# Retiming the expert row gather and the routed-row additions in the DVE/ACT/PE step loop of the sparse MoE path

A Trainium2 kernel in raw Bass, reviewed for correctness before it was run.

## The reference

~~~python
import math
import jax, jax.numpy as jnp
from jax import lax
import numpy as np
D_MODEL = 1024
BATCH = 1
SEQ = 512
DEPTH = 1
EPS = 1e-6
A_HEADS = 4
A_DK = 48
A_DV = 96
A_LOWRANK = 16
A_GATE_TAU = 16.0
A_CHUNK = 64
B_HEADS = 6
B_HEAD_DIM = 64
IDX_HEADS = 4
IDX_DIM = 32
B_TOPK_MAX = 256
B_QBLOCK = 32
C_HEADS = 6
C_HEAD_DIM = 64
C_PATTERNS = ((128, 1), (512, 4), (2048, 16))
C_QBLOCK = 128
D_WIDTH = 384
D_BLOCKS = 8
D_CONV = 4
D_C = 8.0
REL_BUCKETS = 32
REL_MAX_DIST = 2048
N_SOFTMAX_HEADS = B_HEADS + C_HEADS
N_BRANCH = 4
BRANCH_WIDTH = 384
MOE_GROUPS = 4
MOE_EXPERTS_PER_GROUP = 4
N_EXPERTS = MOE_GROUPS * MOE_EXPERTS_PER_GROUP
MOE_TOPK = 2
MOE_HIDDEN = 512
IN_SPLITS = (A_HEADS * A_DK, A_HEADS * A_DK, A_HEADS * A_DV, A_HEADS * A_DV, A_LOWRANK,
             B_HEADS * B_HEAD_DIM, B_HEADS * B_HEAD_DIM, B_HEADS * B_HEAD_DIM,
             IDX_HEADS * IDX_DIM, IDX_DIM, IDX_HEADS,
             C_HEADS * C_HEAD_DIM, C_HEADS * C_HEAD_DIM, C_HEADS * C_HEAD_DIM,
             D_WIDTH, D_WIDTH)
IN_TOTAL = sum(IN_SPLITS)
kernel_name = "hybrid_gla_dsa_dilated_rglru_hmoe"
def rms_norm(x, gain):
    xf = x.astype(jnp.float32)
    y = xf * lax.rsqrt(jnp.mean(xf * xf, axis=-1, keepdims=True) + EPS)
    return (y * gain.astype(jnp.float32)).astype(x.dtype)
def rel_bucket(dist):
    max_exact = REL_BUCKETS // 2
    n = jnp.maximum(dist, 0)
    nf = jnp.maximum(n, 1).astype(jnp.float32)
    large = max_exact + (jnp.log(nf / max_exact) / math.log(REL_MAX_DIST / max_exact)
                         * (REL_BUCKETS - max_exact)).astype(jnp.int32)
    large = jnp.minimum(large, REL_BUCKETS - 1)
    return jnp.where(n < max_exact, n, large)
def gla_mixer(q, k, v, g, a_lr, w_a2, b_a2, gain):
    f32 = jnp.float32
    bsz, T, _ = q.shape
    n = T // A_CHUNK
    log_a = jax.nn.log_sigmoid((a_lr @ w_a2 + b_a2).astype(f32)) / A_GATE_TAU
    shp_k = (bsz, n, A_CHUNK, A_HEADS, A_DK)
    qf = q.astype(f32).reshape(shp_k) * A_DK ** -0.5
    kf = k.astype(f32).reshape(shp_k)
    vf = v.astype(f32).reshape(bsz, n, A_CHUNK, A_HEADS, A_DV)
    b = jnp.cumsum(log_a.reshape(shp_k), axis=2)
    b_last = b[:, :, -1:]
    q_dec = qf * jnp.exp(b)
    k_dec = kf * jnp.exp(-b)
    k_end = kf * jnp.exp(b_last - b)
    causal = jnp.tril(jnp.ones((A_CHUNK, A_CHUNK), dtype=bool))
    att = jnp.where(causal, jnp.einsum('bnchk,bnshk->bnhcs', q_dec, k_dec), 0.0)
    o_intra = jnp.einsum('bnhcs,bnshv->bnchv', att, vf)
    u = jnp.einsum('bnshk,bnshv->bnhkv', k_end, vf)
    decay = jnp.exp(b_last[:, :, 0])
    def step(S, inp):
        d, uu = inp
        return d[..., None] * S + uu, S
    S0 = jnp.zeros((bsz, A_HEADS, A_DK, A_DV), f32)
    _, S_prev = lax.scan(step, S0, (jnp.moveaxis(decay, 1, 0), jnp.moveaxis(u, 1, 0)))
    S_prev = jnp.moveaxis(S_prev, 0, 1)
    o = o_intra + jnp.einsum('bnchk,bnhkv->bnchv', q_dec, S_prev)
    o = o.reshape(bsz, T, A_HEADS, A_DV)
    o = o * lax.rsqrt(jnp.mean(o * o, axis=-1, keepdims=True) + EPS)
    o = o * gain.astype(f32).reshape(A_HEADS, A_DV)
    o = o.reshape(bsz, T, A_HEADS * A_DV) * jax.nn.silu(g.astype(f32))
    return o.astype(q.dtype)
def dsa_mixer(q, k, v, iq, ik, iw, bias_tab):
    f32 = jnp.float32
    bsz, T, _ = q.shape
    k_sel = min(B_TOPK_MAX, T // 4)
    nb = T // B_QBLOCK
    iqf = iq.astype(f32).reshape(bsz, T, IDX_HEADS, IDX_DIM) * IDX_DIM ** -0.5
    ikf = ik.astype(f32)
    iwf = iw.astype(f32) * IDX_HEADS ** -0.5
    qh = q.astype(f32).reshape(bsz, T, B_HEADS, B_HEAD_DIM) * B_HEAD_DIM ** -0.5
    kh = k.reshape(bsz, T, B_HEADS, B_HEAD_DIM)
    vh = v.reshape(bsz, T, B_HEADS, B_HEAD_DIM)
    key_pos = jnp.arange(T)
    def block(i):
        start = i * B_QBLOCK
        q_pos = start + jnp.arange(B_QBLOCK)
        iq_b = lax.dynamic_slice_in_dim(iqf, start, B_QBLOCK, axis=1)
        iw_b = lax.dynamic_slice_in_dim(iwf, start, B_QBLOCK, axis=1)
        q_b = lax.dynamic_slice_in_dim(qh, start, B_QBLOCK, axis=1)
        s = jax.nn.relu(jnp.einsum('bqhd,bsd->bqhs', iq_b, ikf))
        score = jnp.einsum('bqh,bqhs->bqs', iw_b, s)
        score = jnp.where(key_pos[None, :] <= q_pos[:, None], score, -jnp.inf)
        _, idx = lax.top_k(score, k_sel)
        valid = idx <= q_pos[None, :, None]
        k_g = jax.vmap(lambda kk, ii: kk[ii])(kh, idx).astype(f32)
        v_g = jax.vmap(lambda vv, ii: vv[ii])(vh, idx).astype(f32)
        logits = jnp.einsum('bqhd,bqkhd->bqhk', q_b, k_g)
        bias = bias_tab[rel_bucket(q_pos[None, :, None] - idx)].astype(f32)
        logits = logits + jnp.moveaxis(bias, -1, 2)
        logits = jnp.where(valid[:, :, None, :], logits, -jnp.inf)
        p = jax.nn.softmax(logits, axis=-1)
        return jnp.einsum('bqhk,bqkhd->bqhd', p, v_g).astype(q.dtype)
    out = lax.map(block, jnp.arange(nb))
    return jnp.moveaxis(out, 0, 1).reshape(bsz, T, B_HEADS * B_HEAD_DIM)
def _dilated_window(qh, kh, vh, window, dil, bias_tab):
    bsz, T, H, Dh = qh.shape
    n = T // dil
    span = window // dil
    c = math.gcd(C_QBLOCK, n)
    nb = n // c
    def to_sub(t):
        return t.reshape(bsz, n, dil, H, Dh).transpose(0, 2, 1, 3, 4).reshape(bsz * dil, n, H, Dh)
    pad = ((0, 0), (span, 0), (0, 0), (0, 0))
    qs = to_sub(qh).reshape(bsz * dil, nb, c, H, Dh)
    ks = jnp.pad(to_sub(kh), pad)
    vs = jnp.pad(to_sub(vh), pad)
    kidx = (jnp.arange(nb) * c)[:, None] + jnp.arange(c + span)[None, :]
    kb = ks[:, kidx]
    vb = vs[:, kidx]
    rel = jnp.arange(c)[:, None] - jnp.arange(c + span)[None, :] + span
    kpos = kidx - span
    valid = ((rel >= 0) & (rel <= span))[None] & (kpos >= 0)[:, None, :]
    bias = jnp.transpose(bias_tab[rel_bucket(rel * dil)].astype(jnp.float32), (2, 0, 1))
    logits = jnp.einsum('bnqhd,bnkhd->bnhqk', qs, kb) + bias[None, None]
    logits = jnp.where(valid[None, :, None], logits, -jnp.inf)
    m = jnp.max(logits, axis=-1, keepdims=True)
    p = jnp.exp(logits - m)
    l = jnp.sum(p, axis=-1, keepdims=True)
    o = jnp.einsum('bnhqk,bnkhd->bnqhd', p / l, vb)
    lse = (m + jnp.log(l))[..., 0]
    o = o.reshape(bsz, dil, n, H, Dh).transpose(0, 2, 1, 3, 4).reshape(bsz, T, H, Dh)
    lse = lse.transpose(0, 1, 3, 2).reshape(bsz, dil, n, H).transpose(0, 2, 1, 3).reshape(bsz, T, H)
    return o, lse
def dilated_mixer(q, k, v, bias_tab):
    f32 = jnp.float32
    bsz, T, _ = q.shape
    qh = q.astype(f32).reshape(bsz, T, C_HEADS, C_HEAD_DIM) * C_HEAD_DIM ** -0.5
    kh = k.astype(f32).reshape(bsz, T, C_HEADS, C_HEAD_DIM)
    vh = v.astype(f32).reshape(bsz, T, C_HEADS, C_HEAD_DIM)
    outs, lses = [], []
    for window, dil in C_PATTERNS:
        o, lse = _dilated_window(qh, kh, vh, window, dil, bias_tab)
        outs.append(o)
        lses.append(lse)
    w = jax.nn.softmax(jnp.stack(lses, axis=0), axis=0)
    o = jnp.einsum('pbth,pbthd->bthd', w, jnp.stack(outs, axis=0))
    return o.reshape(bsz, T, C_HEADS * C_HEAD_DIM).astype(q.dtype)
def rglru_mixer(y_in, x_in, conv_w, conv_b, w_r, b_r, w_i, b_i, lam):
    f32 = jnp.float32
    bsz, T, W = x_in.shape
    xc = lax.conv_general_dilated(x_in.astype(f32), conv_w.astype(f32)[:, None, :],
                                  window_strides=(1,), padding=[(D_CONV - 1, 0)],
                                  dimension_numbers=('NWC', 'WIO', 'NWC'),
                                  feature_group_count=W) + conv_b.astype(f32)
    xb = xc.reshape(bsz, T, D_BLOCKS, W // D_BLOCKS)
    r = jax.nn.sigmoid(jnp.einsum('btnc,ncd->btnd', xb, w_r.astype(f32)).reshape(bsz, T, W) + b_r.astype(f32))
    i = jax.nn.sigmoid(jnp.einsum('btnc,ncd->btnd', xb, w_i.astype(f32)).reshape(bsz, T, W) + b_i.astype(f32))
    log_a = -D_C * r * jax.nn.softplus(-lam.astype(f32))
    a = jnp.exp(log_a)
    u = jnp.sqrt(-jnp.expm1(2.0 * log_a)) * (i * xc)
    def combine(left, right):
        a1, b1 = left
        a2, b2 = right
        return a1 * a2, a2 * b1 + b2
    _, h = lax.associative_scan(combine, (a, u), axis=1)
    return (jax.nn.gelu(y_in.astype(f32)) * h).astype(x_in.dtype)
def mixer_block(xn, w_in, a_w2, a_b2, a_gain, conv_w, conv_b, lru_wr, lru_br, lru_wi, lru_bi,
                lru_lambda, w_gate, b_gate, w_branch, w_out, rel_bias):
    proj = xn @ w_in
    offsets = np.cumsum(IN_SPLITS)[:-1].tolist()
    (aq, ak, av, ag, alr, bq, bk, bv, iq, ik, iw, cq, ck, cv, dy, dx) = jnp.split(proj, offsets, axis=-1)
    o_a = gla_mixer(aq, ak, av, ag, alr, a_w2, a_b2, a_gain)
    o_b = dsa_mixer(bq, bk, bv, iq, ik, iw, rel_bias[:, :B_HEADS])
    o_c = dilated_mixer(cq, ck, cv, rel_bias[:, B_HEADS:])
    o_d = rglru_mixer(dy, dx, conv_w, conv_b, lru_wr, lru_br, lru_wi, lru_bi, lru_lambda)
    merged = None
    for gi, ob in enumerate((o_a, o_b, o_c, o_d)):
        gate = jax.nn.sigmoid(xn @ w_gate[gi] + b_gate[gi])
        term = gate * (ob @ w_branch[gi])
        merged = term if merged is None else merged + term
    return merged @ w_out
def hier_moe(x, w_rg, b_rg, w_re, b_re, w_g, w_u, w_d):
    f32 = jnp.float32
    bsz, T, Dm = x.shape
    xt = x.reshape(-1, Dm)
    g_logits = (xt @ w_rg).astype(f32) + b_rg.astype(f32)
    g_prob = jax.nn.softmax(g_logits, axis=-1)
    g_sel = jnp.argmax(g_logits, axis=-1)
    g_w = jnp.take_along_axis(g_prob, g_sel[:, None], axis=-1)
    e_logits = ((xt @ w_re).astype(f32) + b_re.astype(f32)).reshape(-1, MOE_GROUPS, MOE_EXPERTS_PER_GROUP)
    e_in = jnp.take_along_axis(e_logits, g_sel[:, None, None], axis=1)[:, 0]
    top_v, top_i = lax.top_k(e_in, MOE_TOPK)
    top_w = jax.nn.softmax(top_v, axis=-1) * g_w
    expert_id = g_sel[:, None] * MOE_EXPERTS_PER_GROUP + top_i
    gates = jnp.sum(jax.nn.one_hot(expert_id, N_EXPERTS, dtype=f32) * top_w[..., None], axis=1)
    out = jnp.zeros(xt.shape, f32)
    for e in range(N_EXPERTS):
        h = jax.nn.silu(xt @ w_g[e]) * (xt @ w_u[e])
        out = out + gates[:, e:e + 1] * (h @ w_d[e]).astype(f32)
    return out.astype(x.dtype).reshape(bsz, T, Dm)
def setup_inputs(seed: int = 0) -> dict:
    key = jax.random.key(seed)
    ks = jax.random.split(key, 32)
    f32 = jnp.float32
    def nrm(k, shape, fan_in, scale=1.0):
        return jax.random.normal(k, shape, f32) * (scale * fan_in ** -0.5)
    def small(k, shape, s):
        return jax.random.normal(k, shape, f32) * s
    bw = D_WIDTH // D_BLOCKS
    u = jax.random.uniform(ks[11], (DEPTH, D_WIDTH), f32, 0.9, 0.999)
    a0 = u ** (1.0 / D_C)
    return {
        "x": jax.random.normal(ks[0], (BATCH, SEQ, D_MODEL), f32),
        "w_in": nrm(ks[1], (DEPTH, D_MODEL, IN_TOTAL), D_MODEL),
        "a_w2": nrm(ks[2], (DEPTH, A_LOWRANK, A_HEADS * A_DK), A_LOWRANK),
        "a_b2": small(ks[3], (DEPTH, A_HEADS * A_DK), 0.1),
        "a_gain": 1.0 + small(ks[4], (DEPTH, A_HEADS * A_DV), 0.02),
        "conv_w": nrm(ks[5], (DEPTH, D_CONV, D_WIDTH), D_CONV),
        "conv_b": small(ks[6], (DEPTH, D_WIDTH), 0.01),
        "lru_wr": nrm(ks[7], (DEPTH, D_BLOCKS, bw, bw), bw),
        "lru_br": small(ks[8], (DEPTH, D_WIDTH), 0.1),
        "lru_wi": nrm(ks[9], (DEPTH, D_BLOCKS, bw, bw), bw),
        "lru_bi": small(ks[10], (DEPTH, D_WIDTH), 0.1),
        "lru_lambda": jnp.log(a0) - jnp.log1p(-a0),
        "w_gate": nrm(ks[12], (DEPTH, N_BRANCH, D_MODEL, D_MODEL), D_MODEL),
        "b_gate": small(ks[13], (DEPTH, N_BRANCH, D_MODEL), 0.02),
        "w_branch": nrm(ks[14], (DEPTH, N_BRANCH, BRANCH_WIDTH, D_MODEL), BRANCH_WIDTH),
        "w_out": nrm(ks[15], (DEPTH, D_MODEL, D_MODEL), D_MODEL, 0.5),
        "rel_bias": small(ks[16], (REL_BUCKETS, N_SOFTMAX_HEADS), 0.1),
        "norm1": 1.0 + small(ks[17], (DEPTH, D_MODEL), 0.02),
        "norm2": 1.0 + small(ks[18], (DEPTH, D_MODEL), 0.02),
        "norm_f": 1.0 + small(ks[19], (D_MODEL,), 0.02),
        "moe_wrg": nrm(ks[20], (DEPTH, D_MODEL, MOE_GROUPS), D_MODEL),
        "moe_brg": small(ks[21], (DEPTH, MOE_GROUPS), 0.01),
        "moe_wre": nrm(ks[22], (DEPTH, D_MODEL, N_EXPERTS), D_MODEL),
        "moe_bre": small(ks[23], (DEPTH, N_EXPERTS), 0.01),
        "moe_wg": nrm(ks[24], (DEPTH, N_EXPERTS, D_MODEL, MOE_HIDDEN), D_MODEL),
        "moe_wu": nrm(ks[25], (DEPTH, N_EXPERTS, D_MODEL, MOE_HIDDEN), D_MODEL),
        "moe_wd": nrm(ks[26], (DEPTH, N_EXPERTS, MOE_HIDDEN, D_MODEL), MOE_HIDDEN),
    }
def reference(x, w_in, a_w2, a_b2, a_gain, conv_w, conv_b, lru_wr, lru_br, lru_wi, lru_bi,
              lru_lambda, w_gate, b_gate, w_branch, w_out, rel_bias, norm1, norm2, norm_f,
              moe_wrg, moe_brg, moe_wre, moe_bre, moe_wg, moe_wu, moe_wd):
    h = x
    for l in range(DEPTH):
        xn = rms_norm(h, norm1[l])
        h = h + mixer_block(xn, w_in[l], a_w2[l], a_b2[l], a_gain[l], conv_w[l], conv_b[l],
                            lru_wr[l], lru_br[l], lru_wi[l], lru_bi[l], lru_lambda[l],
                            w_gate[l], b_gate[l], w_branch[l], w_out[l], rel_bias)
        h = h + hier_moe(rms_norm(h, norm2[l]), moe_wrg[l], moe_brg[l], moe_wre[l], moe_bre[l],
                         moe_wg[l], moe_wu[l], moe_wd[l])
    return rms_norm(h, norm_f)
_drawn_inputs = setup_inputs
def setup_inputs(seed=0):
    import zlib
    import numpy as np
    out = dict(_drawn_inputs(seed))
    spreads = {}
    factors = {'a_b2': 2.934,
     'a_gain': 12.741,
     'conv_b': 3.941,
     'lru_br': 5.238,
     'lru_bi': 3.815,
     'b_gate': 8.0,
     'rel_bias': 3.636,
     'norm1': 2.795,
     'norm_f': 8.028,
     'moe_brg': 63.928,
     'moe_bre': 52.154,
     'norm2': 6.333}
    for name, (base, spread) in spreads.items():
        noise = np.random.default_rng([zlib.crc32(name.encode()), seed]).standard_normal(out[name].shape)
        drawn = base * np.exp(spread * noise) if base else spread * noise
        out[name] = __import__('jax').numpy.asarray(drawn.astype(out[name].dtype))
    for name, factor in factors.items():
        out[name] = (out[name] * factor).astype(out[name].dtype)
    return out
~~~

## The kernel before

This version passed the check below.

Parts that the change does not touch are left out, as marked.

~~~python
import math
from contextlib import ExitStack
import numpy as np
import concourse.bass as bass
from concourse import mybir
F32 = mybir.dt.float32
F16 = mybir.dt.float16
U32 = mybir.dt.uint32
I32 = mybir.dt.int32
ALU = mybir.AluOpType
ACT = mybir.ActivationFunctionType
AX = mybir.AxisListType
P = 128
T = 512
NT = T // P
D = 1024
KD = D // P
EPS = 1e-6
A_HEADS, A_DK, A_DV, A_RANK, A_TAU, A_CHUNK = 4, 48, 96, 16, 16.0, 64
NCH = T // A_CHUNK
HEADS, HD = 6, 64
IDX_HEADS, IDX_DIM = 4, 32
TOPK = 128
PATTERNS = ((128, 1), (512, 4), (2048, 16))
W = 384
KW = W // P
LRU_BLOCKS = 8
LRU_C = 8.0
BUCKETS, MAX_DIST = 32, 2048
NBR = 4
GROUPS, EPG = 4, 4
NE = GROUPS * EPG
HID = 512
KH = HID // P
CAP = 96
CHUNK = 2048
WSCALE = 64.0
HSCALE = 1.0 / 16
W16 = 1024.0
LAST = 2
AHEAD = 4
FIRST = 5
LOOK = 5
PRE = 1
LISTS = 448
SPLIT_AT = {1: (0,), 2: (1,), 3: (2,), 5: (3, 4)}
NOWHERE = 2 * T
SKEW = 16
STEP = P // SKEW
BIG = -1e30
TAKEN = -3e38
GELU_C = math.sqrt(2.0 / math.pi)
SPLITS = (("aq", 192), ("ak", 192), ("av", 384), ("ag", 384), ("alr", 16), ("bq", 384), ("bk", 384), ("bv", 384),
# ... lines 54 to 59 left out
PROJ = (("iq", "T"), ("aq0", "pack"), ("aq1", "ikpack"), ("dx", "T"), ("dy", "T"), ("ak", "pad"), ("av", "R"),
        ("ag", "R"), ("bq", "T"), ("bk", "T"), ("bv", "R"), ("cq", "T"), ("ck", "T"), ("cv", "R"))
WIDTH = dict(SPLITS)
CHUNKS, CEND = [], {}
for _n, _kind in PROJ:
# ... lines 65 to 68 left out
    else:
        _w = WIDTH[_n]
        CHUNKS += [(_kind, "w_in", COL0[_n] + _i, min(P, _w)) for _i in range(0, _w, P)]
    CEND[_n] = len(CHUNKS)
EARLY_M = 2
for _m in range(EARLY_M):
    CHUNKS += [("gate", _b, _m * P, P) for _b in range(NBR)]
CEND["early"] = len(CHUNKS)
PAIRS = [(_m, _b) for _b in (2, 0) for _m in range(EARLY_M)] + [(_m, _b) for _m in range(EARLY_M, KD) for _b in (0, 2)]
PAIR0 = {}
for _m, _b in PAIRS:
    PAIR0[_m, _b] = len(CHUNKS)
    if _m >= EARLY_M:
        CHUNKS += [("gate", _b, _m * P, P), ("gate", _b + 1, _m * P, P)]
    CHUNKS += [("branch", _b, _m * P, P)]
TERMS = [(_m, _b + _j) for _m, _b in PAIRS for _j in range(2)]
SUMMED = [max(_i for _i, (_m, _) in enumerate(TERMS) if _m == _k) + 1 for _k in range(KD)]
CEND["merge"] = len(CHUNKS)
CHUNKS += [("out", "w_out", _m * P, P) for _m in range(KD)]
NC_ = len(CHUNKS)
CS, CW, CLEN = 4, 5, KD * P
MAIN = (("iq", 1), ("aq0", 1), ("aq1", 1), ("dx", 3), ("dy", 3), ("ak", 2), ("av", 3),
        ("ag", 3), ("bq", 3), ("bk", 3), ("bv", 3), ("cq", 3), ("ck", 3), ("cv", 3), ("oTa", 3),
        ("early", NBR * EARLY_M), ("oTc", 3), ("gate", NBR * (KD - EARLY_M)), ("hgT", 8), ("x2T", 8))
MEND = {}
# ... lines 94 to 111 left out
STEPS = []
for _e in range(NE + 1):
    if _e < NE:
        STEPS += [("g", _e, 0), ("g", _e, 1), ("u", _e, 0), ("u", _e, 1)]
    if _e >= 1:
        STEPS += [("d", _e - 1, 0), ("d", _e - 1, 1)]
ROUTED = NE - LAST
_at = STEPS.index(("u", ROUTED, 0))
STEPS[_at:_at + 4] = STEPS[_at + 2:_at + 4] + STEPS[_at:_at + 2]
CUT = STEPS.index(("d", NE - 1, 0))
def steps_to(kind, e):
    return STEPS.index((kind, e, 1)) + 1
def rel_bucket(dist):
    exact = BUCKETS // 2
    if dist < exact:
        return dist
    big = exact + int(np.float32(np.log(np.float32(dist) / np.float32(exact)) / np.float32(math.log(MAX_DIST / exact))
                                 * np.float32(BUCKETS - exact)))
    return min(big, BUCKETS - 1)
NCST = 3 * P + 40
PACKED = {"pack": (("alr", A_RANK), ("iw", IDX_HEADS)), "ikpack": (("ik", IDX_DIM),)}
# ... lines 133 to 166 left out
def build(nc, d, out):
    ctx = ExitStack()
    with ctx:
        sems = {}
        def S(name):
            if name not in sems:
                sems[name] = ctx.enter_context(nc.semaphore(name))
            return sems[name]
        arena = ctx.enter_context(nc.sbuf_tensor("arena", [P, 49292], F32))
        def view(at, *shape):
            n = int(np.prod(shape))
            v = arena[:, at:at + n]
            if len(shape) == 2:
                v = v.rearrange("p (a b) -> p a b", b=shape[1])
            elif len(shape) == 3:
                v = v.rearrange("p (a b c) -> p a b c", b=shape[1], c=shape[2])
            return v
# ... lines 184 to 188 left out
        XS = 13312
# ... lines 190 to 194 left out
        QKB = 17408
        bd = view(QKB, 2, KW, W)
        def two_halves(at, a, b):
            n = a * b // 2
            return [view(at + j * n, a, b // 2).bitcast(F16) for j in range(2)]
        bqT, bkT = two_halves(QKB, KW, T), two_halves(QKB + 1536, KW, T)
        CVR = 20480
        xc, tr, ti, sq_ = (view(CVR + 1536 * i, KW, T) for i in range(4))
        bv, cqT = two_halves(CVR, NT, W), two_halves(CVR + 1536, KW, T)
        ckT, cv = two_halves(CVR + 3072, KW, T), two_halves(CVR + 4608, NT, W)
        hres = view(CVR, NT, D)
        AR = 26624
        aqT, akT, av, ag = view(AR, 2, T), view(AR + 1024, 2, T), view(AR + 2048, NT, W), view(AR + 3584, NT, W)
        DR = 31744
        dxp = view(DR, KW, T + 3)
        dyT = view(DR + 1548, KW, T)
        iqT, ikT, alrT = view(DR + 3084, T), view(DR + 3596, T), view(DR + 4108, T)
        iwT = alrT[64:64 + IDX_HEADS, :]
        OT = (DR + 1548, AR, AR + 1536, 36364)
        oTh = [view(a, KW, T // 2).bitcast(F16) for a in OT]
        oTl = [view(a + 768, KW, T // 2).bitcast(F16) for a in OT]
        SEL0 = 37900
        sel = [None, view(SEL0, 256), view(SEL0 + 256, 384), view(SEL0 + 640, 512)]
        rel = view(39052, 2, T)
        gate_t = view(39052, 2, T)
        GR = 40076
        zb, na, b16, eb, kd, ek = (view(GR + 1024 * i, 2, T) for i in range(6))
        seg = arena[:, GR + 5120:GR + 6144]
        diag = view(GR, NT, P)
        attm = view(GR + 6144, 2, 4, P)
        St = view(GR + 7168, 2, NCH + 1, A_DV)
        bias = view(GR, 2 * HEADS, T)
        lg = [view(a, T) for a in (GR + 6144, GR + 6656, 39052)]
        pr = [view(a, T) for a in (GR + 7168, GR + 7680, 39052 + T)]
        PT = (GR + 8192, GR + 8704, AR + 3072)
        pT_hi = [view(a, T // 2).bitcast(F16) for a in PT]
        pT_lo = [view(a + T // 2, T // 2).bitcast(F16) for a in PT]
        merged = view(GR, KD, T)
        mh, ml = view(XS, KD, T // 2).bitcast(F16), view(XS + 2048, KD, T // 2).bitcast(F16)
        gterm = view(SEL0, T)
        gate_early = [view(a + T * i, T) for a, n in ((DR, 3), (34828, 3), (XS + 3072, 2)) for i in range(n)]
        hg = view(9216, NT, D)
        hgT_f = view(28672, 2, T)
        sq_dump = view(DR, NT, P)
        EW = [24576, 36864]
        wg = [view(a, KD, HID) for a in EW]
        wu = [view(a + 4096, KD, HID) for a in EW]
        wd = [view(a + 8192, KH, D) for a in EW]
        hT = view(0, KH, T)
        sg = view(2048, 2, T)
        onorm = view(4096, NT, D)
        STAGE = [17408, 24576, 29696, 44172, 46220, 26624, 33292, 35340, 4096, 6144, 11264]
        SPLIT = [(40076, 41100), (42124, 43148), (37388, 38412), (0, 1024), (2048, 3072), (28672, 31744)]
        EARLY, READY = 5, 10
        NS, NW = len(STAGE), len(SPLIT)
        SLOT = [*range(READY), *range(FIRST), READY]
        for _c in range(len(SLOT), len(STEPS)):
            SLOT.append(SLOT[_c - NS])
        def landed(c):
            return 16 * SLOT[:c + 1].count(SLOT[c])
        def splits_ahead(c):
            return max((i + 1 for i in range(c) if SLOT[i] == SLOT[c]), default=0)
        stage = [arena[:, STAGE[i]:STAGE[i] + CHUNK] for i in SLOT]
        w_hi = [arena[:, a:a + CHUNK // 2].bitcast(F16) for a, _ in SPLIT]
        w_lo = [arena[:, a:a + CHUNK // 2].bitcast(F16) for _, a in SPLIT]
        gain2 = arena[:, 48268:48268 + D]
        x2 = [view(XS + 2048 * j, NT, D // 2).bitcast(F16) for j in range(2)]
        def token_half(v):
            return v.bitcast(F16).rearrange("p (k c) -> p k c", c=CAP)
        sgr, hid = view(48268, KH * CAP), view(48268 + 384, KH * CAP)
        onehot_T = [arena[:, a:a + 256].bitcast(F16) for a in (48268 + 768, 8192 + 768)]
        yout = [arena[:, 9216 + D * i:9216 + D * (i + 1)] for i in range(2)]
        hgT = [[view(19456 + 512 * i + 256 * j, KH * CAP // 2).bitcast(F16) for j in range(2)] for i in range(2)]
        yg = [view(STAGE[SLOT[len(STEPS) - NS + t]], 2, D) for t in range(NT)]
        nf, nf_dense = arena[:, 2048:2048 + D], arena[:, 8192:8192 + D]
        y16 = [[arena[:, 9216 + D * i + 512 * j:9216 + D * i + 512 * (j + 1)].bitcast(F16) for j in range(2)] for i in range(2)]
        tok_iota = arena[:, 32768:32768 + T]
        def sb(name, shape):
            return ctx.enter_context(nc.sbuf_tensor(name, shape, F32))
        cst = sb("cst", [P, NCST])
        tokid, beaten_by, place_below = cst[:, 3 * P:3 * P + 4], cst[:, 3 * P + 4:3 * P + 20], cst[:, 3 * P + 20:3 * P + 40]
        spread = view(OT[3], P)
        cst16 = ctx.enter_context(nc.sbuf_tensor("cst16", [P, 2 * P + CAP], F16))
        earlier, allones, places16 = cst16[:, 0:P], cst16[:, P:2 * P], cst16[:, 2 * P:]
        ident, glamask, future = cst[:, 0:P], cst[:, P:2 * P], cst[:, 2 * P:3 * P]
        btab = arena[0:BUCKETS + 2, CVR + 4608:CVR + 4608 + T + P]
        bias_rows = arena[0:2 * HEADS, CVR + 5248:CVR + 5248 + T + P]
        relb = sb("relb", [BUCKETS + 2, 2 * HEADS])
        NROW = 74
        rows = sb("rows", [NROW, P])
        cols = sb("cols", [P, NROW])
        c_norm1, c_norm2, c_bgate = cols[:, 0:8], cols[:, 8:16], cols[:, 16:48]
        c_convw, c_convb, c_br, c_bi, c_lam, c_b2 = (cols[:, 48:60], cols[:, 60:63], cols[:, 63:66], cols[:, 66:69],
                                                     cols[:, 69:72], cols[:, 72:74])
        n1rows = arena[0:KD, GR + 6144:GR + 6144 + P]
        n1cols = sb("n1cols", [P, KD])
        half = sb("half", [P, 38])
        sp = sb("sp", [P, 8, 3])
        ones = sb("ones", [P, 1])
        eps = sb("eps", [P, 1])
        stat = sb("stat", [P, 4, NT])
        wa2 = sb("wa2", [A_RANK, 4 * 64])
        gain = sb("gain", [P, W])
        iw = sb("iw", [P, NT, IDX_HEADS])
        m8 = sb("m8", [P, 8])
        nmx = sb("nmx", [P, 4])
        lsum = sb("lsum", [P, 2, HEADS])
        rl = sb("rl", [P, 2, HEADS])
        ostat = sb("ostat", [P, NT * A_HEADS])
        wr = sb("wr", [P, KD, GROUPS + NE])
        rbias = sb("rbias", [P, GROUPS + NE])
        rt = sb("rt", [P, 16, NT, 4])
        gates = sb("gates", [P, NT, NE])
        rlog = sb("rlog", [P, NT, GROUPS + NE])
        beat = sb("beat", [P, 2, NT * (GROUPS + 1), EPG * EPG])
        beat_flat = beat[:, :, :, :].rearrange("p a b c -> p (a b c)")
        xgT = [[token_half(view(8192 + 384 * j, KD * CAP // 2)) for j in range(2)],
               [token_half(beat_flat[:, 0:KD * CAP // 2]), token_half(view(39436, KD * CAP // 2))]]
        onehot = [v.rearrange("p (t c) -> p t c", c=P) for v in (arena[:, 39820:39820 + NT * P // 2].bitcast(F16),
                                                                 beat_flat[:, 384:384 + NT * P // 2].bitcast(F16))]
        def x_at(c):
            kind, e, hf = STEPS[c]
            if e < NE - 1 and (kind, hf) in (("g", 1), ("u", 0)):
                return e + 1, 1 - hf
            return None
        place = sb("place", [P, 3, NT, GROUPS + 1, EPG])
        etop = sb("etop", [P, 2, NT, NE])
        ssq = sb("ssq", [P, NT, KD])
        sel16 = ctx.enter_context(nc.sbuf_tensor("sel16", [P, NT, NE], F16))
        selj = sb("selj", [P, 2, NT, NE])
        rank = ctx.enter_context(nc.sbuf_tensor("rank", [P, NT, NE], F16))
        total = sb("total", [P, 2])
        wsel = sb("wsel", [P, 2, NT])
        told = ctx.enter_context(nc.sbuf_tensor("told", [P, NT, 4, NE], F16))
        slotv = sb("slotv", [P, LAST])
        slotw = sb("slotw", [P, LAST])
        row_of = ctx.enter_context(nc.sbuf_tensor("row_of", [P, NE], U32))
        fits = ctx.enter_context(nc.sbuf_tensor("fits", [1, 1], I32))
        ps = [ctx.enter_context(nc.psum_tensor(f"bank{i}", [P, 512], F32)) for i in range(8)]
        main, aux, lgb = ps[0:2], ps[2:4], ps[4:6]
        oa_bank = ((ps[6], ps[7]), (ps[4], ps[5]))
        sum_bank = ((ps[2], ps[3]), (ps[6], ps[7]), (ps[4], ps[5]), (ps[0], ps[1]))
        scratch, y_rows = d["bias_scratch"], d["y_rows"]
        def y_bank(e):
            return ps[0:2] if e == NE - 1 else ps[4:6]
        MIXW = 20 + 1 + 1
        block = ctx.enter_context(nc.Block())
        def onehot_views(e):
            return (onehot[e % 2][:, :, 0:CAP], places16.unsqueeze(1).to_broadcast([P, NT, CAP]),
                    rank[:, :, e].unsqueeze(2).to_broadcast([P, NT, CAP]))
        def row_bank(part, e, j):
            return ps[6 + part] if e or not j else ps[2 + part]
        def landed_count(c):
            return 16 * sum({"branch": 2, "pack": 3, "ikpack": 2}.get(CHUNKS[j][0], 1) for j in range(c % CS, c + 1, CS))
        PACK0 = KD * 2 * A_DK
        def pad_columns(half_):
            return half_.rearrange("p (k a c) -> p k a c", a=2, c=64)
        def halves_of(j):
            g, c = divmod(j - MEND["ag"], KW)
            dst = (bqT, bkT, bv, cqT, ckT, cv)[g]
            scale = (HD ** -0.5 if g in (0, 3) else 1.0) / WSCALE
            if g in (2, 5):
                return [v[:, :, c * P:(c + 1) * P] for v in dst], scale, lambda b: b[:, :].rearrange("p (t c) -> p t c", c=P)
            return [v[:, c, :] for v in dst], scale, lambda b: b[:, :]
        def split_views(c, halves):
            kind, _, _, width = CHUNKS[c]
            dst, src = halves[c % CW], cstage[c % CS]
            if kind in ("pad", "pack", "ikpack"):
                return (dst.rearrange("p (a c) -> p a c", c=64)[:, :, 64 - A_DK:64],
                        src[:, 0:KD * width].rearrange("p (a c) -> p a c", c=A_DK))
            n = 2 * KW * P if kind == "branch" else KD * width
            return dst[:, 0:n], src[:, 0:n]
        def packed_views(c, halves):
            dst, src = pad_columns(halves[c % CW]), cstage[c % CS]
            if CHUNKS[c][0] == "ikpack":
                return ((dst[:, :, :, 0:IDX_DIM // 2], src[:, PACK0:PACK0 + KD * IDX_DIM]
                         .rearrange("p (k a n) -> p k a n", a=2, n=IDX_DIM // 2)),)
            iw0 = PACK0 + KD * A_RANK
            return ((dst[:, :, 0, 0:A_RANK], src[:, PACK0:iw0].rearrange("p (k n) -> p k n", n=A_RANK)),
                    (dst[:, :, 1, 0:IDX_HEADS], src[:, iw0:iw0 + KD * IDX_HEADS].rearrange("p (k n) -> p k n", n=IDX_HEADS)))
        @block.sync
        def _(sp_):
            for t in range(NT):
                sp_.dma_start(xs[:, t, :], d["x"][0, t * P:(t + 1) * P, :]).then_inc(S(f"tokens_in{t}"), 16)
            def mixer_load(c):
                kind, name, col, width = CHUNKS[c]
                if c >= CS:
                    sp_.wait_ge(S("c_split"), c - CS + 1)
                landed, slot = S(f"c_landed{c % CS}"), cstage[c % CS]
                if kind == "branch":
                    for j in range(2):
                        src = d["w_branch"][0, name + j].rearrange("(k p) n -> p k n", p=P)[:, :, col:col + width]
                        sp_.dma_start(slot[:, j * KW * P:(j + 1) * KW * P].rearrange("p (k n) -> p k n", n=P), src
                                      ).then_inc(landed, 16)
                    return
                src = d["w_gate"][0, name] if kind == "gate" else d[name][0]
                if kind in PACKED:
                    at = PACK0
                    for n, w in PACKED[kind]:
                        sp_.dma_start(slot[:, at:at + KD * w].rearrange("p (k n) -> p k n", n=w),
                                      src.rearrange("(k p) n -> p k n", p=P)[:, :, COL0[n]:COL0[n] + w]).then_inc(landed, 16)
                        at += KD * w
                sp_.dma_start(slot[:, 0:KD * width].rearrange("p (k n) -> p k n", n=width),
                              src.rearrange("(k p) n -> p k n", p=P)[:, :, col:col + width]).then_inc(landed, 16)
            def stage_load(c):
                kind, e, hf = STEPS[c]
                k = 2 if kind == "d" else 4
                src = d["moe_w" + kind][0, e][k * P * hf:k * P * (hf + 1), :]
                src = src.rearrange("(k p) n -> p k n", k=k) if kind == "d" else src.rearrange("(p k) n -> p k n", k=k)
                sp_.dma_start(stage[c].rearrange("p (k n) -> p k n", k=k), src).then_inc(S(f"stage_landed{SLOT[c]}"), 16)
            for c in range(NC_):
                if c == CEND["early"] + 9:
                    sp_.wait_ge(S("o_done"), 2 * NT)
                    sp_.dma_start(hres, d["x"][0].rearrange("(t p) n -> p t n", p=P)).then_inc(S("xres_landed"), 16)
                    for e in range(EARLY):
                        stage_load(e)
                if CEND["cv"] + AHEAD <= c < CEND["cv"] + 2 * AHEAD:
                    i = c - CEND["cv"] - AHEAD
                    nothing = bass.AP(d["c_tab"].tensor, d["c_tab"].offset + (BUCKETS + 2) * (T + P), [(0, 2 * P), (1, D)])
                    sp_.dma_start(y_rows[2 * P * i:2 * P * (i + 1), :], nothing).then_inc(S(f"tokens_in{i}"), 16)
                mixer_load(c)
            sp_.wait_ge(S("merge_done"), 4 * KD)
            for c in range(EARLY, READY - 2):
                stage_load(c)
            for c in range(READY, READY + FIRST):
                sp_.wait_ge(S("split_done"), splits_ahead(c))
                stage_load(c)
            sp_.wait_ge(S("out_full"), KD)
            for c in range(READY - 2, READY):
                stage_load(c)
            sp_.wait_ge(S("path_known"), 1)
            fit = sp_.value_load(fits[:, :], min_val=0, max_val=1)
            with sp_.If(fit):
                for c in range(READY + FIRST, len(STEPS)):
                    if splits_ahead(c):
                        sp_.wait_ge(S("split_done"), splits_ahead(c))
                    else:
                        sp_.wait_ge(S("x2l_ready"), NT)
                    stage_load(c)
                for i in range(2):
                    sp_.wait_ge(S(f"y_stored{i}"), 16 * (ROUTED // 2))
                for t in range(NT):
                    sp_.wait_ge(S("split_done"), len(STEPS) - NS + t + 1)
                    sp_.dma_start(yg[t], y_rows.rearrange("(j t p) n -> t p j n", j=2, p=P)[t]
                                  ).then_inc(S(f"tokens_in{t}"), 16)
# ... lines 440 to 515 left out
        def _(act):
# ... lines 517 to 553 left out
            for name, n in (("norm2", 8), ("b_gate", 32), ("conv_w", 12), ("conv_b", 3), ("lru_br", 3),
                            ("lru_bi", 3), ("lru_lambda", 3)):
                src = d[name][0]
                if len(src.shape) == 2:
                    src = src.rearrange("a b -> (a b)")
                act.dma_start(rows[at:at + n, :], src.rearrange("(a b) -> a b", b=P)).then_inc(S("rows_landed"), 16)
# ... lines 560 to 804 left out
            with act.If(fit):
# ... lines 806 to 818 left out
                link(act.activation(stat[:, 2, 0:1], ones[:, 0:1], ACT.Silu))
                for c, (kind, e, hf) in enumerate(STEPS):
                    if FIRST + PRE <= c + LOOK < CUT:
                        split(c + LOOK)
# ... lines 823 to 829 left out
                    if c and x_at(c - 1):
                        x_hi(*x_at(c - 1))
                        x_lo(*x_at(c - 1))
                    if STEPS[c - 1][0] == "u" and STEPS[c - 1][2] and STEPS[c - 1][1] < NE - 1:
                        eh = STEPS[c - 1][1]
                        act.wait_ge(S("h_ready"), eh + 1)
                        if eh >= 2:
# ... lines 837 to 872 left out
        def _(pe):
# ... lines 874 to 1183 left out
            with pe.If(fit):
# ... lines 1185 to 1240 left out
                first_gate()
                for c, (kind, e, hf) in enumerate(STEPS):
                    if c < 2:
                        if x_at(c):
# ... lines 1245 to 1344 left out
        def _(dve):
# ... lines 1346 to 1360 left out
            def flat(v):
                s = v.shape
                if len(s) == 3:
                    return v.rearrange("p a b -> p (a b)")
                return v
# ... lines 1366 to 1709 left out
            x2_lo(0)
            dve.wait_ge(S("rank_full"), 1)
            link(dve.tensor_copy(flat(rank[:, :, :]), ps[5][:, 0:NT * NE]))
            sig("onehot_ready", tt(*onehot_views(0), ALU.is_equal))
            dve.wait_ge(S("rank_full"), 2)
            link(dve.tensor_reduce(total[:, 0:1], ps[4][:, 0:NE], axis=AX.X, op=ALU.max))
            sig("path_known", ts(fits[:, :], total[0:1, 0:1], float(CAP), None, ALU.is_le))
            for t in range(1, NT):
                x2_lo(t)
            def choices():
                link(ts(place[:, 2, :, :, :], place[:, 0, :, :, :], 0.5, None, ALU.is_lt))
                link(tt(selj[:, 0, :, :].rearrange("p t (g e) -> p t g e", e=EPG), place[:, 2, :, 1:, :], group, ALU.mult))
                link(tt(selj[:, 1, :, :], sel16[:, :, :], selj[:, 0, :, :], ALU.subtract))
                for j in range(2):
                    link(tt(etop[:, j, :, :], elog, selj[:, j, :, :], ALU.mult))
                    link(dve.tensor_reduce(R1(7, j), etop[:, j, :, :], axis=AX.X, op=ALU.add))
                sig("rt_diff", tt(R1(8), R1(7, 1), R1(7, 0), ALU.subtract))
            w1, w2 = wsel[:, 0, :].unsqueeze(2), wsel[:, 1, :].unsqueeze(2)
            def weights():
                dve.wait_ge(S("rt_exp"), 2)
                link(dve.tensor_reduce(R1(11), R(2), axis=AX.X, op=ALU.add))
                link(dve.reciprocal(R1(11), R1(11)))
                link(ts(R1(12), R1(9), 1.0, None, ALU.add))
                link(dve.reciprocal(R1(12), R1(12)))
                link(tt(w1, R1(12), R1(11), ALU.mult))
                link(tt(w2, w1, R1(9), ALU.mult))
            def ending(add_experts, nf):
                def normed(t):
                    dve.wait_ge(S("rms_ready"), 4 + t)
                    link(dve.reciprocal(stat[:, 3, t:t + 1], stat[:, 2, t:t + 1]))
                    if t == 0:
                        dve.wait_ge(S("nf_landed"), 16)
                    sig("y_done", stt(onorm[:, t, :], hres[:, t, :], stat[:, 3, t:t + 1], nf, ALU.mult, ALU.mult))
                for t in range(NT + 1):
                    if t < NT:
                        add_experts(t)
                    if t >= 1:
                        normed(t - 1)
            fit = dve.value_load(fits[:, :], min_val=0, max_val=1)
            before = dict(state["sig"])
            with dve.If(fit):
                new_chain("dve_step_body", before)
                def first_lo(j):
                    dve.wait_ge(S("xgT_lo_full"), j + 1)
                    tell("first_lo", dve.tensor_copy(xgT[0][1][:, 4 * j:4 * j + 4, :].rearrange("p a b -> p (a b)"),
                                                     row_bank(1, 0, j)[:, 0:4 * CAP]))
                def h_lo(e):
                    dve.wait_ge(S("hhi_done"), e + 1)
                    tell("hlo_done", tt(hgT[e % 2][1], hid, hgT[e % 2][0], ALU.subtract))
                def add_rows(t):
                    dve.wait_ge(S(f"tokens_in{t}"), 48)
                    for j in range(2):
                        link(stt(hres[:, t, :], yg[t][:, j, :], wsel[:, j, t:t + 1], hres[:, t, :], ALU.mult, ALU.add))
                def y_lo(e):
                    for j in range(2):
                        dve.wait_ge(S("y_out"), 2 * e + j + 1)
                        tell("ylo_done", stt(y16[e % 2][1][0:CAP, 512 * j:512 * (j + 1)], y_bank(e)[j][0:CAP, :],
                                            slotw[0:CAP, e - ROUTED:e - ROUTED + 1], y16[e % 2][0][0:CAP, 512 * j:512 * (j + 1)],
                                            ALU.mult, ALU.subtract))
                def tell_rows():
                    sig("told_ready", stt(told[:, :, 0, :], selj[:, 1, :, :], float(T), told[:, :, 1, :], ALU.mult, ALU.add))
                def tell_weights():
                    for j, w in enumerate((w1, w2)):
                        link(tt(selj[:, j, :, :], selj[:, j, :, :], w.to_broadcast([P, NT, NE]), ALU.mult))
                    link(tt(gates[:, :, :], selj[:, 0, :, :], selj[:, 1, :, :], ALU.add))
                    link(ts(gates[:, :, :], gates[:, :, :], W16, None, ALU.mult))
                    link(dve.tensor_copy(told[:, :, 2, :], gates[:, :, :]))
                    sig("told_ready", tt(told[:, :, 3, :], gates[:, :, :], told[:, :, 2, :], ALU.subtract))
                def read_list(e):
                    dve.wait_ge(S("xlo_done"), 2 * e)
                    first = 0 if e == 1 else e
                    got = ps[7][0:CAP, LISTS:LISTS + 4 * NE].rearrange("p (e a) -> p a e", a=4)
                    if e >= ROUTED:
                        i = e - ROUTED
                        w_ = slotw[0:CAP, i:i + 1]
                        link(dve.tensor_copy(w_, got[:, 2, e:e + 1]))
                        link(tt(w_, w_, got[:, 3, e:e + 1], ALU.add))
                        link(ts(w_, w_, 1.0 / (HSCALE * W16 * (WSCALE if i < LAST - 1 else 1.0)), None, ALU.mult))
                        link(ts(slotv[0:CAP, i:i + 1], got[:, 1, e:e + 1], float(NOWHERE), None, ALU.add))
                    sig("token_read", ts(row_of[0:CAP, first:e + 1], got[:, 0, first:e + 1], float(NOWHERE), None, ALU.add))
                def next_onehot(e):
                    if e >= 2:
                        dve.wait_ge(S("xgT_lo_full"), max(2 * e - 2, 4))
                    tell("onehot_ready", tt(*onehot_views(e), ALU.is_equal))
                link(dve.memset(onehot[1][:, :, CAP:], 0.0))
                next_onehot(1)
                choices()
                tell_rows()
                for j in range(2):
                    first_lo(j)
                for i in range(FIRST, FIRST + PRE):
                    split(i)
                for c, (kind, e, hf) in enumerate(STEPS):
                    if e and kind == "g" and not hf and e + 1 < NE:
                        next_onehot(e + 1)
                    if FIRST + PRE <= c + LOOK < CUT:
                        split(c + LOOK)
                    if c >= 2 and x_at(c - 2) and x_at(c - 2)[1]:
                        read_list(x_at(c - 2)[0])
                    if c == 3 * NE:
                        weights()
                    if c == 3 * NE + 6:
                        tell_weights()
                    if kind == "u" and hf:
                        dve.wait_ge(S("sg_ready"), e + 1)
                        dve.wait_ge(S("chunk_used"), steps_to("u", e))
                        b0 = 2 * (e % 2)
                        if e:
                            dve.wait_ge(S("hlo_done"), e)
                        tell("h_ready", stt(hid, sgr, HSCALE / WSCALE, ps[b0 + 1][:, 0:KH * CAP],
                                            ALU.mult, ALU.mult))
                    if STEPS[c - 1][0] == "u" and STEPS[c - 1][2] and STEPS[c - 1][1] < NE - 1:
                        h_lo(STEPS[c - 1][1])
                    if kind == "d" and hf and e >= ROUTED:
                        y_lo(e)
                    if (kind, e, hf) == ("g", NE - 1, 0):
                        dve.wait_ge(S("gain2_landed"), 32)
                        for i in range(LAST):
                            tell("onehot_ready", ts(onehot_T[i][0:CAP, :], tok_iota[0:CAP, :], slotv[0:CAP, i:i + 1], None, ALU.is_equal))
                    if c >= len(STEPS) - NT:
                        for t in ((0,), (), (1,), (2, 3))[c - len(STEPS) + NT]:
                            add_rows(t)
                def add_last(t):
                    dve.wait_ge(S("sum_full"), t + 1)
                    for j in range(2):
                        h_ = hres[:, t, 512 * j:512 * (j + 1)]
                        ins = tt(h_, sum_bank[t][j][:, :], h_, ALU.add)
                        if j == 0:
                            link(ins)
                    sig("moe_done", ins)
                ending(add_last, nf)
            with dve.Else():
                new_chain("dve_step_body", before)
                choices()
                weights()
                for j, w in enumerate((w1, w2)):
                    link(tt(selj[:, j, :, :], selj[:, j, :, :], w.to_broadcast([P, NT, NE]), ALU.mult))
                link(tt(gates[:, :, :], selj[:, 0, :, :], selj[:, 1, :, :], ALU.add))
                link(ts(gates[:, :, :], gates[:, :, :], 0.5, None, ALU.mult))
                n = y = 0
                for e in range(NE):
                    for m in range(KH):
                        dve.wait_ge(S("sg_ready"), n + 1)
                        if m == 0 and e >= 1:
                            dve.wait_ge(S("e_used"), e)
                        link(stt(sg[:, n % 2, :], sg[:, n % 2, :], 1.0, ps[n % 2][:, :], ALU.add, ALU.mult))
                        sig("h_ready", tt(hT[:, m, :], sg[:, n % 2, :], ps[2 + n % 2][:, :], ALU.mult))
                        n += 1
                    for t in range(NT):
                        for hf in range(2):
                            dve.wait_ge(S("y_full"), y + 1)
                            h_ = hres[:, t, hf * 512:(hf + 1) * 512]
                            sig("acc_done", stt(h_, ps[4 + y % 4][:, :], gates[:, t, e:e + 1], h_, ALU.mult, ALU.add))
                            y += 1
                ending(lambda t: sig("moe_done", ts(total[:, 1:2], total[:, 0:1], 1.0, None, ALU.mult)), nf_dense)
_INS = ["x", "w_in", "a_w2", "a_b2", "a_gain", "conv_w", "conv_b", "lru_wr", "lru_br", "lru_wi", "lru_bi", "lru_lambda",
        "w_gate", "b_gate", "w_branch", "w_out", "rel_bias", "norm1", "norm2", "norm_f", "moe_wrg", "moe_brg",
        "moe_wre", "moe_bre", "moe_wg", "moe_wu", "moe_wd"]
def kernel(**inputs):
    import concourse.bacc as _bacc
    from concourse.bass_utils import run_bass_kernel_spmd as _run
    nc = _bacc.Bacc("TRN2", target_bir_lowering=False, num_devices=1)
    arrays, d = {}, {}
    given = {n: np.ascontiguousarray(inputs[n]) for n in _INS}
    given.update(zip(("c_sq", "c_half", "c_slots", "c_tab", "c_sel"), constants()))
    for name, a in given.items():
        arrays[f"in_{name}"] = a
        d[name] = nc.dram_tensor(f"in_{name}", a.shape, mybir.dt.from_np(a.dtype), kind="ExternalInput").ap()
    d["bias_scratch"] = nc.dram_tensor("bias_scratch", (2 * HEADS, P, T + P), F32, kind="Internal").ap()
    d["x2_rows"] = nc.dram_tensor("x2_rows", (T, D), F32, kind="Internal").ap()
    d["y_rows"] = nc.dram_tensor("y_rows", (2 * T, D), F32, kind="Internal").ap()
    out = nc.dram_tensor("out_0", (1, T, D), F32, kind="ExternalOutput").ap()
    build(nc, d, out)
    r = _run(nc, [arrays], core_ids=[0])
    return r.results[0]["out_0"]
~~~

## The change

The second half of the next expert's row gather moves from the first up-projection step to the second. The two halves then sit at least two steps apart, and the PE, ACT and DVE have more room between filling and draining banks 6 and 7. Every consumer follows through `x_at`. The routed-row additions at the end are rebalanced so that the last step adds one token tile instead of two.

~~~diff
--- before.py
+++ after.py
@@ -313,10 +313,10 @@
         onehot = [v.rearrange("p (t c) -> p t c", c=P) for v in (arena[:, 39820:39820 + NT * P // 2].bitcast(F16),
                                                                  beat_flat[:, 384:384 + NT * P // 2].bitcast(F16))]
         def x_at(c):
             kind, e, hf = STEPS[c]
-            if e < NE - 1 and (kind, hf) in (("g", 1), ("u", 0)):
-                return e + 1, 1 - hf
+            if e < NE - 1 and hf and kind in ("g", "u"):
+                return e + 1, int(kind == "u")
             return None
         place = sb("place", [P, 3, NT, GROUPS + 1, EPG])
         etop = sb("etop", [P, 2, NT, NE])
         ssq = sb("ssq", [P, NT, KD])
@@ -1826,9 +1826,9 @@
                         dve.wait_ge(S("gain2_landed"), 32)
                         for i in range(LAST):
                             tell("onehot_ready", ts(onehot_T[i][0:CAP, :], tok_iota[0:CAP, :], slotv[0:CAP, i:i + 1], None, ALU.is_equal))
                     if c >= len(STEPS) - NT:
-                        for t in ((0,), (), (1,), (2, 3))[c - len(STEPS) + NT]:
+                        for t in ((0,), (), (1, 2), (3,))[c - len(STEPS) + NT]:
                             add_rows(t)
                 def add_last(t):
                     dve.wait_ge(S("sum_full"), t + 1)
                     for j in range(2):
~~~

## The check

The check is the build for the chip, then a run in the instruction-level simulator with its race detector on. The run must end, and the outputs must be finite and agree with the reference within bounds. The ways it can end:

A. it passes
B. a data race: two accesses to the same memory (SBUF, PSUM or DRAM) that nothing orders, a PSUM bank conflict among them
C. a semaphore race: a wait that different increments can meet, or an increment or clear that is not ordered with a wait and can change what the wait sees
D. deadlock or hang: instructions wait on each other for ever, whether the build finds the cycle, the simulator stops, or the run times out
E. NaN or inf turns up in an output or on the way
F. wrong values: finite, but they differ from the reference by more than the check allows
G. a read of memory that was never written or still holds another tile's data, or an access out of bounds
H. the build refuses the kernel: no space, an operand or instruction that the hardware rules do not allow, or a check of the builder such as low-precision accumulation
I. the chip stops the program with an error

## The review, before the run

**What moves.** `x_at` now returns `(e+1, 0)` at `("g", e, 1)` and `(e+1, 1)` at `("u", e, 1)`; the second half used to be at `("u", e, 0)`. ACT drains at `x_at(c - 1)`. DVE runs `read_list` at `x_at(c - 2)` when the half is 1. So every `read_list` also runs one step later.

**Step order near the end.** The swap at `ROUTED = 14` turns that block into g14,0 g14,1 d13,0 d13,1 u14,0 u14,1. Then come g15,0 g15,1 u15,0 u15,1 d14,0 d14,1 d15,0 d15,1. With L = `len(STEPS)`, u14,0 is L-10, u14,1 is L-9, g15,0 is L-8 and g15,1 is L-7.

**slotv, the least trusted place.** `read_list(15)` is the only visible writer of column 1: `link(ts(slotv[0:CAP, i:i + 1], got[:, 1, e:e + 1], ...))` with i = 15-14 = 1.
- Before, c-2 = L-10, so it ran at c = L-8 (g15,0). It stands earlier in the loop body than the `(kind, e, hf) == ("g", NE - 1, 0)` block.
- Now c-2 = L-9, so it runs at L-7 (g15,1).
- The block at g15,0 still loops `for i in range(LAST)` and reads `slotv[0:CAP, i:i + 1]` for i = 0 and 1.
- Column 0 comes from `read_list(14)` at d12,1 and is fine. Column 1 is read one whole step before its only visible write.
- `slotv` is its own `sb("slotv", [P, LAST])`, and no memset of it is shown. The read therefore takes never-written bytes, which are NaN in the simulator.
- If that read were let through, `is_equal` against NaN would give zeros. `onehot_T[1]` would be all zero and expert 15's contribution would vanish from its tokens, giving finite but wrong values.
- Waits do not help, because both instructions are on the DVE in the wrong program order.

**WAR on slotv.** The early read is a `tell`, and the later write follows linked `slotw` instructions on the same in-order engine. The waits in `link` hold the write behind the read, so no race report is expected here.

**slotw.** `y_lo(15)` reads column 1 at d15,1, after g15,1. Safe on the DVE; any ACT reader is not shown.

**onehot reuse.** `next_onehot(e+1)` at g(e),0 waits `xgT_lo_full >= max(2(e+1)-2, 4)`, which for e of 2 or more is both halves of expert e-1. The second half now comes from PE step u(e-2),1, still earlier than g(e),0. For c = 4 the count of 4 is reached by the PE at c = 3. No cycle.

**xgT.** Gate half 1 of expert e needs x half 1. ACT drains it in the step after u(e-1),1: d(e-2),0 in general, g1,0 for e = 1 and g15,0 for e = 15. All precede g(e),1. The buffer's previous reader, expert e-2, is finished.

**Banks 6 and 7.** Half 1 is written at least two steps after half 0, so ACT has more time. DVE reads the list columns of bank 7 at d(e-2),1 behind `xlo_done >= 2 * e`. The next expert's `onehot_ready` is told at g(e),0, after that read, for e of 2 or more. For e = 1 the list read is at c = 5 and `next_onehot(2)` at c = 4, so that trip needs a PE wait on `token_read`, which is not shown. It is the second suspicion.

**Hang.** ACT's drain at g15,0 needs only PE u14,1. DVE `read_list(15)` needs `xlo_done >= 30` from ACT at g15,0. Neither waits on a later PE step in the code shown.

**add_rows.** The last four steps are d14,0 d14,1 d15,0 d15,1. Tile 2 moves to d15,0. Its wait `tokens_in2 >= 48` depends on `y_stored` for experts below 14 and `split_done` of L-8, all earlier. Each t is still added once and before `add_last`. Safe.

**Space, shapes, dtypes.** Unchanged.

Chances: A 4%, B 9%, C 1%, D 4%, E 17%, F 25%, G 39%, H 0.5%, I 0.5%.
Forecast: G

## The result

The version read memory that it had not written, or went out of bounds.

~~~text
RuntimeError: Attempt to read data for sbuf tensor slotv (id: 41) accessed memory that's uninitialized
~~~

## The repair

A later version passed the same check. Against the failing version:

~~~diff
--- before.py
+++ after.py
@@ -308,20 +308,20 @@
         rlog = sb("rlog", [P, NT, GROUPS + NE])
         beat = sb("beat", [P, 2, NT * (GROUPS + 1), EPG * EPG])
         beat_flat = beat[:, :, :, :].rearrange("p a b c -> p (a b c)")
         xgT = [[token_half(view(8192 + 384 * j, KD * CAP // 2)) for j in range(2)],
                [token_half(beat_flat[:, 0:KD * CAP // 2]), token_half(view(39436, KD * CAP // 2))]]
         onehot = [v.rearrange("p (t c) -> p t c", c=P) for v in (arena[:, 39820:39820 + NT * P // 2].bitcast(F16),
                                                                  beat_flat[:, 384:384 + NT * P // 2].bitcast(F16))]
         def x_at(c):
             kind, e, hf = STEPS[c]
-            if e < NE - 1 and hf and kind in ("g", "u"):
-                return e + 1, int(kind == "u")
+            if e < NE - 1 and (kind, hf) in (("g", 1), ("u", 0)):
+                return e + 1, 1 - hf
             return None
         place = sb("place", [P, 3, NT, GROUPS + 1, EPG])
         etop = sb("etop", [P, 2, NT, NE])
         ssq = sb("ssq", [P, NT, KD])
         sel16 = ctx.enter_context(nc.sbuf_tensor("sel16", [P, NT, NE], F16))
         selj = sb("selj", [P, 2, NT, NE])
         rank = ctx.enter_context(nc.sbuf_tensor("rank", [P, NT, NE], F16))
         total = sb("total", [P, 2])
         wsel = sb("wsel", [P, 2, NT])
~~~

## Why

**The fault.** The changed `x_at` moves the second half of the next expert's gather from `("u", e, 0)` to `("u", e, 1)`. `read_list` is tied to it by `if c >= 2 and x_at(c - 2) and x_at(c - 2)[1]:`, so every `read_list` moves one step later too. The consumer that matters here does not follow `x_at`. It is tied to a fixed step: `if (kind, e, hf) == ("g", NE - 1, 0):`.

**Counting the steps.** Four steps for expert 0, six for each of experts 1 to 15 and two at the end make 96. Expert e, from 1 on, starts at step 4 + 6(e - 1), so expert 14 starts at 82. The swap at `ROUTED = NE - LAST` = 14 puts the two down steps of expert 13 ahead of the two up steps of expert 14:

- 82, 83: g14,0 and g14,1
- 84, 85: d13,0 and d13,1
- 86, 87: u14,0 and u14,1
- 88, 89: g15,0 and g15,1

**Before the change.** `x_at(86)` was `(15, 1)`, so `read_list(15)` ran at c = 88. In the loop body it stands above the `("g", NE - 1, 0)` block, so it wrote `slotv` column 15 - 14 = 1 in the same trip, before that column was read.

**After the change.** `x_at(86)` is None and `x_at(87)` is `(15, 1)`, so `read_list(15)` runs at c = 89. At c = 88 the block loops `for i in range(LAST)` and at i = 1 reads `slotv[0:CAP, i:i + 1]`. The only visible write is `link(ts(slotv[0:CAP, i:i + 1], ...))` inside `read_list`, and for column 1 that is still a trip away. No memset of `slotv` is visible. Column 0 is in order: `read_list(14)` follows `x_at(79)` and runs at c = 81. The message names `slotv` as uninitialized, which agrees.

**Why only this expert.** The old order had no step to spare here. Without the swap, u14,1 would be step 85 and `read_list(15)` would run at 87, ahead of 88. The swap removes the two down steps that otherwise lie between the last up step and the next gate step. No wait could repair the order, because reader and writer are both on the DVE, with the reader first in program order.

**The repair.** It restores the two lines of `x_at` and nothing else. `x_at(86)` is again `(15, 1)`, `read_list(15)` returns to c = 88 above the block, and column 1 is written before it is read. This removes the cause and does not merely quiet the check. It also gives up the later gather for all experts, although the fault found here touches only expert 15.

The `add_rows` line `((0,), (), (1, 2), (3,))` is not in the repair. It stays in the version that passed and has nothing to do with the failure.

A narrower way would keep the new `x_at` and build `onehot_T` at `("g", NE - 1, 1)`, after `read_list(15)`. That is not run, and the PE code that consumes `onehot_T` is left out above.

**Not settled.** The message gives neither the column nor the instruction; both come from the count. Whether the new `x_at` would have met a further fault behind this one is not shown.

## On a chip

It could do harm on a chip. By the code, `onehot_T[1]` would be built from whatever bytes `slotv` column 1 held earlier, so expert 15's rows could be matched to the wrong tokens or to none. The Trainium skill's page "PSUM — Partial Sum Buffer" says the VectorE queue is strict FIFO, and the later write also stands behind the waits of the linked `slotw` instructions, so it cannot reach the earlier read; no chip run is shown.

## The review in hindsight

The review found the fault and chose the right letter. The deciding step was to write out the step order around the swap, place `read_list(15)` at L-7 and see that the g15,0 block at L-8 "still loops `for i in range(LAST)` and reads `slotv[0:CAP, i:i + 1]` for i = 0 and 1". It also checked that column 0 was safe, which pins the uninitialized bytes to column 1.

Two small flaws remain. The "second suspicion", that for e = 1 the list read at c = 5 follows `next_onehot(2)` at c = 4, is not new. In the earlier version `read_list(1)` ran at c = 4, and `next_onehot` stands above it in the loop body, so the two had the same order in a version that passed; what the change does is widen that gap by a step.

The review also gave F 25% and E 17% after it had established a first read ahead of the only visible write. With `slotv` a tensor of its own and no memset of it visible, the read itself was the first thing to be reported, so more weight belonged on G.

It did not remark that the swap at `ROUTED` is what left this one expert without a spare step.

## What to carry to other kernels

When a helper that schedules work by step is shifted, list every consumer of what that work produces and sort them into those that follow the helper and those pinned to a fixed step; the pinned ones do not move. Count the first and last trips, and any trip where the step order was rearranged by hand, with real indices, since the slack there can differ from the middle of the loop. For a producer and a consumer on one engine, compare the positions in program order: no semaphore count makes up for a read placed ahead of its write.
